# A change to a kernel

A Trainium2 kernel in raw Bass. Each change is traced through the code before it is run; then its result is given, and at the end why.

## The inputs

From the reference program:

~~~python
D_MODEL = 1024
BATCH = 1
SEQ = 1024
DEPTH = 1
CHUNK = 64
D_MIX = D_MODEL
W_GROUP = D_MIX // 4
GMLP_GROUPS = 4
GMLP_DG = W_GROUP // GMLP_GROUPS
GMLP_CHUNK = 128
DSA_HEADS = 4
DSA_HEAD_DIM = W_GROUP // DSA_HEADS
IDX_HEADS = 8
IDX_DIM = 32
DSA_TOPK = 256
DSA_QBLK = 128
POOL_GROUPS = 4
POOL_DG = W_GROUP // POOL_GROUPS
POOL_WINDOWS = (2, 4, 8, 16)
SWA_HEADS = 4
SWA_KV_HEADS = 2
SWA_HEAD_DIM = W_GROUP // SWA_HEADS
SWA_WINDOW = 128
REL_BUCKETS = 32
REL_MAX_DIST = 1024
D_FF = 2816
CONV_WIDTH = 3
EPS = 1e-6
NEG_INF = -1e30
IN_WIDTHS = (2 * W_GROUP,
             W_GROUP, W_GROUP, W_GROUP,
             IDX_HEADS * IDX_DIM, IDX_DIM, IDX_HEADS,
             W_GROUP,
             W_GROUP,
             SWA_KV_HEADS * SWA_HEAD_DIM,
             SWA_KV_HEADS * SWA_HEAD_DIM)
N_IN = (2 * W_GROUP + 3 * W_GROUP + IDX_HEADS * IDX_DIM + IDX_DIM + IDX_HEADS
        + W_GROUP + W_GROUP + 2 * SWA_KV_HEADS * SWA_HEAD_DIM)
def setup_inputs(seed: int = 0) -> dict:
    key = jax.random.key(seed)
    ks = jax.random.split(key, 20)
    def nrm(k, shape, s):
        return jax.random.normal(k, shape, jnp.float32) * s
    return {
        "x": nrm(ks[0], (BATCH, SEQ, D_MODEL), 1.0),
        "c": nrm(ks[1], (BATCH, D_MODEL), 1.0),
        "w_ada": nrm(ks[2], (DEPTH, D_MODEL, 6 * D_MODEL), 0.5 * D_MODEL ** -0.5),
        "b_ada": nrm(ks[3], (DEPTH, 6 * D_MODEL), 0.01),
        "norm1_g": 1.0 + nrm(ks[4], (DEPTH, D_MODEL), 0.02),
        "norm2_g": 1.0 + nrm(ks[5], (DEPTH, D_MODEL), 0.02),
        "w_in": nrm(ks[6], (DEPTH, D_MODEL, N_IN), D_MODEL ** -0.5),
        "gmlp_ws": nrm(ks[7], (DEPTH, GMLP_GROUPS, GMLP_CHUNK, GMLP_CHUNK), GMLP_CHUNK ** -0.5),
        "gmlp_bs": 1.0 + nrm(ks[8], (DEPTH, GMLP_GROUPS, GMLP_CHUNK), 0.02),
        "pool_w": nrm(ks[9], (DEPTH, POOL_GROUPS, POOL_DG, POOL_DG), POOL_DG ** -0.5),
        "pool_scale": 0.5 + nrm(ks[10], (DEPTH, W_GROUP), 0.1),
        "swa_sinks": nrm(ks[11], (DEPTH, SWA_HEADS), 0.5),
        "rel_bias": nrm(ks[12], (REL_BUCKETS, DSA_HEADS + SWA_HEADS), 0.5),
        "mix_out_g": 1.0 + nrm(ks[13], (DEPTH, D_MIX), 0.02),
        "w_out": nrm(ks[14], (DEPTH, D_MIX, D_MODEL), D_MIX ** -0.5),
        "ffn_w_up": nrm(ks[15], (DEPTH, D_MODEL, 2 * D_FF), D_MODEL ** -0.5),
        "ffn_conv_w": nrm(ks[16], (DEPTH, CONV_WIDTH, D_FF), CONV_WIDTH ** -0.5),
        "ffn_conv_b": nrm(ks[17], (DEPTH, D_FF), 0.01),
        "ffn_w_down": nrm(ks[18], (DEPTH, D_FF, D_MODEL), D_FF ** -0.5),
        "final_g": 1.0 + nrm(ks[19], (D_MODEL,), 0.02),
    }
def setup_inputs(seed=0):
    import zlib
    import numpy as np
    out = dict(_drawn_inputs(seed))
    spreads = {}
    factors = {'b_ada': 3.544,
     'norm1_g': 5.956,
     'norm2_g': 8.0,
     'gmlp_bs': 8.0,
     'swa_sinks': 8.0,
     'mix_out_g': 8.0,
     'ffn_conv_b': 8.0,
     'final_g': 2.83}
    for name, (base, spread) in spreads.items():
        noise = np.random.default_rng([zlib.crc32(name.encode()), seed]).standard_normal(out[name].shape)
        drawn = base * np.exp(spread * noise) if base else spread * noise
        out[name] = __import__('jax').numpy.asarray(drawn.astype(out[name].dtype))
    for name, factor in factors.items():
        out[name] = (out[name] * factor).astype(out[name].dtype)
    return out
~~~

## The kernel

This version passes the check below. Parts that the changes do not touch are left out, as marked.

~~~python
from contextlib import ExitStack
import numpy as np
import concourse.bass as bass
from concourse import mybir
F32 = mybir.dt.float32
F32R = mybir.dt.float32r
F16 = mybir.dt.float16
I32 = mybir.dt.int32
U8 = mybir.dt.uint8
ALU = mybir.AluOpType
ACT = mybir.ActivationFunctionType
AX = mybir.AxisListType.X
P = 128
D = 1024
S = 1024
KD = D // P
NBLK = S // P
HALF = 512
HB = HALF // P
# ... lines 20 to 26 left out
HEADS, HD = 4, 64
# ... lines 28 to 47 left out
    at, n = {}, 0
    for b in TOP_BLOCKS:
        at[b] = n
# ... lines 51 to 55 left out
def build(nc, a, out):
    with ExitStack() as ctx:
        def at(name, shape, offset):
            return nc.alloc_sbuf_tensor_at(name, shape, F32, offset=BASE + offset)
        def sem(name):
            return ctx.enter_context(nc.semaphore(name))
        RA, RB, RC, RD, RE, RG, RH = 0, 65536, 98304, 131072, 155648, 163840, 180736
# ... lines 63 to 68 left out
        gm = at("gm", [P, NBLK, 2 * W], RA + 24704)
        gm_sq = at("gm_sq", [P, 2, W], RA + 41088)
        y_hi = at("y_hi", [P, KD, HALF], RA)
        y_lo = at("y_lo", [P, KD, HALF], RA + 16384)
        act_hi = at("act_hi", [P, 8, HALF], RA)
        act_lo = at("act_lo", [P, 8, HALF], RA + 16384)
        x2_of = [at("x2_0", [P, KD, HALF], RA + 32768), at("x2_1", [P, KD, HALF], RD)]
        p_late = at("p_late", [P, 2, 4, P], RA + 28672)
        swa_bias = at("swa_bias", [P, HEADS, 2 * P], RA + 43136)
        swa_bias_in = at("swa_bias_in", [P, HEADS, 2 * P], RC + 24704)
        bias_0 = at("bias_0", [P, HEADS, HALF], RA + 49152)
        logit4 = at("logit4", [P, 4, HALF], RA + 57344)
        conv_in = at("conv_in", [P, 2, 2 + HALF], RA + 49152)
        conv_t = at("conv_t", [P, 2, HALF], RA + 53760)
        act_f = at("act_f", [P, 2, HALF], RA + 57856)
        fin_o = at("fin_o", [P, KD, HALF], RA + 49152)
# ... lines 85 to 94 left out
        h2_lo = at("h2_lo", [P, KD, HALF], RB + 16384)
        sum_x = at("sum_x", [P, S], RB + 8192)
        rms_x = at("rms_x", [P, S], RB + 12288)
# ... lines 98 to 103 stand in the diff
        kiwi_lo = at("kiwi_lo", [64, S], RC + 4096)
        stage = [at("stage_0", [P, S], RC + 24704), at("stage_1", [P, S], RC + 4096),
                 at("stage_2", [P, S], RC + 8192)]
        zc = [at("zc_0", [P, 16 + S], RC + 16384), at("zc_1", [P, 16 + S], RC + 20544)]
        y = at("y", [P, NBLK, D], RC)
# ... lines 109 to 114 left out
        w_ada0 = at("w_ada0", [P, 2, 2, D], RD)
        w_first = [at(f"w_first_{i}", [P, 2, KD, P], o) for i, o in enumerate((RD + 16384, RD + 24576, RG))]
# ... lines 117 to 119 left out
        w_ada1 = at("w_ada1", [P, 2, D], RE)
# ... lines 121 to 128 left out
        fbias = at("fbias", [HEADS * 2, S + P], RG + 4608)
# ... lines 130 to 132 left out
        unread_of = [nc.alloc_sbuf_tensor_at(f"unread_{i}", [P, 2, S], U8, offset=BASE + o)
                     for i, o in enumerate((RC + 28800, RG))]
        junk_late = nc.alloc_sbuf_tensor_at("junk_late", [P, 4, W], U8, offset=BASE + RG + 2048)
        w_raw = at("w_raw", [P, 2, KD, P], RH)
# ... lines 137 to 139 left out
        def small(name, shape):
            t = at(name, shape, small_at[0])
            small_at[0] += -(-4 * int(np.prod(shape[1:])) // 32) * 32
            assert BASE + small_at[0] <= 229344, small_at[0]
            return t
        ident = small("ident", [P, P])
        ws_t = small("ws_t", [P, 4, P])
# ... lines 147 to 152 stand in the diff
        ones = small("ones", [P, P])
        conv_w = small("conv_w", [P, NF, 4])
        gm_b = small("gm_b", [P, 4])
# ... lines 156 to 160 left out
        mod = small("mod", [P, 48])
        scale_g = small("scale_g", [P, 2, KD])
# ... lines 163 to 170 left out
        b_scale = small("b_scale", [P, KD])
# ... lines 172 to 186 left out
        ps = ctx.enter_context(nc.psum_tensor("ps", [P, 8, 512], F32))
        h2_t = (ps[:, 2], ps[:, 3])
        found, bound, keep = (ps[:, 7, 384 + 4 * i:388 + 4 * i] for i in range(3))
# ... lines 190 to 195 stand in the diff
        qk_dram = nc.dram_tensor("qk_dram", (2, 2 * HEADS, HD, S), F32, kind="Internal")
        def backwards(ap):
            *dims, (step, n) = ap.ap
# ... lines 199 to 202 left out
        x_loaded = [sem(f"x_loaded_{i}") for i in range(4)]
        ada_w_first = [sem(f"ada_w_first_{i}") for i in range(KD)]
        ada_w_rest = [sem(f"ada_w_rest_{i}") for i in range(2)]
# ... lines 206 to 211 stand in the diff
        mod_ready = sem("mod_ready")
        bias_row_made = sem("bias_row_made")
        bias_row_out = sem("bias_row_out")
# ... lines 215 to 218 left out
        squares_added = sem("squares_added")
# ... lines 220 to 222 left out
        rms_spread = sem("rms_spread")
        rms_kept = sem("rms_kept")
        y_turned = sem("y_turned")
        norm_scaled = sem("norm_scaled")
# ... lines 227 to 232 stand in the diff
        unit_out = sem("unit_out")
        wi_turned = sem("wi_turned")
# ... lines 235 to 317 left out
        dve_chain = sem("dve_chain")
# ... lines 319 to 327 left out
        def group_bases(h):
            n, f, res = half_base(h) + N_OUT, 0, []
            for g, nf in enumerate(GROUPS):
                res.append((g, nf, n, n + 2 * nf, f))
                n += 2 * nf + KD
                f += nf
# ... lines 334 to 339 stand in the diff
        IDLE_BANK = 5
        BY_POOL = 2
# ... lines 342 to 355 left out
        def w_of(n):
            at_ = {0: 0, 1: 1, N_FIRST: 2}.get(n)
# ... lines 358 to 363 stand in the diff
            return 2 * (b // HB) + b % 2
        def sq_bank(h, g):
# ... lines 366 to 372 left out
                                  qk_dram.ap()[part, 0:HEADS].rearrange("h d s -> d h s")[:, :, P * b:P * b + P]
                                  ).then_inc(q_loaded[b % 2], 16)
# ... lines 375 to 385 stand in the diff
                if i == 0:
                    sp.dma_start(rel[:], a["rel_bias"]).then_inc(rel_loaded, 16)
                    sp.dma_start(onehot[:], a["onehot"]).then_inc(rel_loaded, 16)
            for name, dst in (("b_ada", b_ada), ("norm_g", norm_g), ("ident", ident)):
# ... lines 390 to 411 stand in the diff
            for name, dst in (("mix_g", mix_g), ("fin_g", fin_g), ("conv_w", conv_w), ("gm_b", gm_b),
                              ("ws_t", ws_t), ("pool_c", pool_c)):
                sp.dma_start(dst[:], a[name]).then_inc(params_loaded, 16)
            sp.dma_start(sinks[:], a["sinks"].partition_broadcast(P)).then_inc(params_loaded, 16)
            sp.dma_start(pool_s[:], a["pool_s"].partition_broadcast(P)).then_inc(params_loaded, 16)
            for i in range(4, KD):
                load_ada(i)
# ... lines 419 to 421 left out
            for n in range(ADA_UNIT, N_IN):
                if n == N_FIRST:
                    sp.wait_ge(qi_stored, 64)
                if n >= N_FIRST:
# ... lines 426 to 442 left out
            def loads(first, count, h):
                with sp.Fori(0, count // 2, 1) as i:
                    for j in range(2):
                        sp.wait_ge(w_lo_ready, first + j - 1 + 2 * i)
                        sp.dma_start(w_raw[:, (first + j) % 2], w[first - N_HALF * h + j + 2 * i]
                                     ).then_inc(w_loaded[(first + j) % 2], 16)
# ... lines 449 to 479 left out
            for n in range(N_SEQ, N_SEQ + 2):
                sp.wait_ge(w_lo_ready, n - 1)
                sp.dma_start(w_raw[:, n % 2], w[0]).then_inc(w_loaded[n % 2], 16)
# ... lines 483 to 486 left out
        def _(pool):
            def w_lo_unit(slot, ready, i=None):
                pool.wait_ge(w_hi_ready, ready)
                pool.tensor_tensor(r(w_lo[:, slot]), w_raw[:, slot], w_hi[:, slot],
                                   ALU.subtract).then_inc(w_lo_ready, 1)
            def lo(n):
                hi_t, lo_t = w_of(n)
                raw = w_raw[:, n % 2]
                pool.wait_ge(w_hi_ready, n + 1)
                if n == U_KIWI:
                    raw, hi_t, lo_t = raw[:, :, 64:], hi_t[:, :, 64:], hi_t[:, :, 64:]
                pool.tensor_tensor(r(lo_t), raw, hi_t, ALU.subtract).then_inc(w_lo_ready, 1)
# ... lines 499 to 512 left out
            pool.wait_ge(w_lo_ready, N_FIRST)
# ... lines 514 to 516 left out
            def ada_products(n):
                for c in (16 + 2 * (n - ADA_UNIT), 17 + 2 * (n - ADA_UNIT)):
                    pool.wait_ge(ada_w_rest[c % 2], 16 * (n - ADA_UNIT + 1))
                    t = w_ada1[:, c % 2]
                    pool.tensor_tensor(t, t, cond[:], ALU.mult).then_inc(ada_weighted, 1)
# ... lines 522 to 528 left out
            for n in range(N_FIRST, N_IN):
# ... lines 530 to 538 left out
                if n >= U_POOL:
                    pool.wait_ge(w_lo_ready, n + 2)
                if n == U_POOL:
# ... lines 542 to 546 left out
                    pool.sem_inc(pool_summed, 1)
# ... lines 548 to 554 left out
                elif n == U_POOL + 4:
                    doubled(win_b, 4, win_a, 0)
                    doubled(win_a, 8, win_b, 64)
                    pool.sem_inc(pool_summed, 1)
# ... lines 559 to 562 left out
            pool.sem_inc(pool_ready, 1)
# ... lines 564 to 566 left out
            def masked_bias(I):
# ... lines 568 to 570 left out
                pool.tensor_tensor(bias_e[:, I % 2, 0:P * (b + 1)], backwards(bias_0[:, hd, 0:P * (b + 1)]),
                                   score[:, SC[b]:SC[b] + P * (b + 1)], ALU.add).then_inc(bias_and_mask, 1)
            def late_masked_bias(I):
# ... lines 574 to 578 left out
                pool.tensor_tensor(t, t, backwards(score[:, SC[b]:SC[b] + P * (b + 1)]), ALU.add).then_inc(bias_and_mask, 1)
# ... lines 580 to 587 left out
            for h in range(2):
# ... lines 589 to 601 left out
                for j in range(2):
                    n = nb + N_OUT + j
                    pool.wait_ge(w_hi_ready, n + 1)
                    pool.tensor_tensor(r(up_lo[j][:]), w_raw[:, n % 2], up_hi[:, j], ALU.subtract).then_inc(w_lo_ready, 1)
# ... lines 606 to 638 left out
            pool.wait_ge(rms_kept, 2)
# ... lines 640 to 643 left out
        def _(act):
            def split_hi(slot, ready_sem, ready, used):
# ... lines 646 to 648 left out
                act.activation(r(w_hi[:, slot]), w_raw[:, slot], ACT.Copy).then_inc(w_hi_ready, 1)
            def hi(n):
                rs, rv = raw_ready(n)
# ... lines 652 to 663 stand in the diff
                    act.wait_ge(squares_added, n - 1)
                act.activation(sq_x(n) if n else sum_x[:], x_sb[:, n], ACT.Square, scale=D ** -0.5).then_inc(squares_ready, 1)
# ... lines 666 to 678 stand in the diff
                    act.activation(r(hi_t(g)), h2_t[g % 2], ACT.Identity, bias=bias(g)).then_inc(norm_hi, 1)
                    after(g)
# ... lines 681 to 690 stand in the diff
            def relus(quad):
                for i in range(4 * quad, 4 * quad + 4):
                    n = DOTS[i][2]
# ... lines 694 to 699 left out
            def pool_scale(row, sums, win):
                rows = slice(row, row + 64)
                act.activation(sums[rows, 32:], sums[rows, 32:], ACT.Copy, scale=1.0 / win).then_inc(pool_scaled, 1)
            def v_evac(g):
# ... lines 704 to 706 left out
                act.activation(dst, ps[:, 4 + g % 3].rearrange("p (b c) -> p b c", b=HB), ACT.Copy).then_inc(v_out, 1)
            def stack_queries(b):
                for j, part in enumerate((0, 1, 0)):
# ... lines 710 to 712 left out
            def evac(n):
                act.wait_ge(unit_done, n + 1)
                src = ps[:, bank_of(n):bank_of(n) + 2].rearrange("p b c -> p (b c)")
                f = ACT.Copy
# ... lines 717 to 737 left out
                if U_Q <= n < U_V:
# ... lines 739 to 741 left out
                    act.activation(r(qk_hi[:]), qk_f[:], ACT.Copy).then_inc(qk_hi_ready, 1)
            def ada_sums(n):
                for c in (16 + 2 * (n - ADA_UNIT), 17 + 2 * (n - ADA_UNIT)):
                    act.wait_ge(ada_weighted, c - 15)
                    t = w_ada1[:, c % 2]
                    act.activation(t, t, ACT.Copy, accum_out=ada[:, c:c + 1]).then_inc(ada_rest_summed, 1)
# ... lines 748 to 761 left out
            for j in range(2):
                act.activation(r(ki_st[IDX_DIM * j:IDX_DIM * j + IDX_DIM]), kiwi[0:IDX_DIM], ACT.Copy).then_inc(ki_hi_ready, 1)
# ... lines 764 to 797 left out
            def gate_inputs(b):
                act.wait_ge(gm_turned, b + 1)
                act.activation(gm[:, b], ps[:, 4 + b % 2], ACT.Copy).then_inc(gm_out, 1)
# ... lines 801 to 807 left out
            def swa_probs_back(b, j):
# ... lines 809 to 812 left out
                if b == 0:
                    act.activation(swa_pt[:, j, 1::2], src[:, 1::2], ACT.Copy).then_inc(swa_probs, 1)
                else:
                    act.activation(swa_pt[:, j], src, ACT.Copy).then_inc(swa_probs, 1)
# ... lines 817 to 829 left out
            for h in range(2):
# ... lines 831 to 840 left out
                def probs_back(i, e):
# ... lines 842 to 845 left out
                    act.activation(p_t[:, e, 0:b + 1], ps[:, 1].rearrange("p (h c) -> p h c", h=4)[:, 0:b + 1],
                                   ACT.Copy).then_inc(dsa_probs, 1)
# ... lines 848 to 935 left out
                for i, g in enumerate(Y_ORDER):
                    act.wait_ge(y_turned, KD * h + i + 1)
                    act.activation(r(y_hi[:, g]), ps[:, Y_BANKS[h][i]], ACT.Copy, scale=mix_g[:, g:g + 1]).then_inc(norm_hi, 1)
                def square(g, j, J, q, bank):
                    act.wait_ge(squares_added, q - 1)
                    act.wait_ge(residual_added, J + 3)
                    act.activation(ps[:, bank + j], x2_of[h][:, g], ACT.Square, scale=D ** -0.5).then_inc(squares_ready, 1)
# ... lines 943 to 953 left out
                def split_first_up(j):
                    n = nb + N_OUT + j
                    act.wait_ge(*raw_ready(n))
                    act.activation(r(up_hi[:, j]), w_raw[:, n % 2], ACT.Copy).then_inc(w_hi_ready, 1)
# ... lines 958 to 982 left out
                def conv_input(f, row, u, done=None):
# ... lines 984 to 986 left out
                    act.activation(conv_in[:, u, 0:2], halo[:, row], ACT.Copy).then_inc(halo_in, 1)
                    act.wait_ge(halo_in, f + 1)
                    act.activation(conv_in[:, u, 2:], ps[:, u], ACT.Copy)
                    act.activation(halo[:, row], ps[:, u, HALF - 2:], ACT.Copy).then_inc(halo_out, 1)
# ... lines 991 to 997 left out
                def act_split(f, tile, u):
                    act.wait_ge(act_ready, f + 1)
                    act.activation(r(act_hi[:, tile]), act_f[:, u], ACT.Copy).then_inc(act_hi_ready, 1)
# ... lines 1001 to 1051 left out
            root(4, FIN_BANKS[1])
            for g in range(BY_POOL):
                act.activation(fin_o[:, g], x2_of[1][:, g], ACT.Copy, scale=fin_g[:, g:g + 1]).then_inc(final_scaled, 1)
            act.wait_ge(rms_spread, 6)
            act.activation(sum2[:], ps[:, 6], ACT.Copy).then_inc(rms_kept, 1)
# ... lines 1057 to 1060 left out
        def _(dve):
            def vlink(ins):
                link(dve, dve_chain, ins)
            def add_squares(n0, count, ring, acc):
                for n in range(n0, n0 + count):
                    dve.wait_ge(squares_ready, n + 1)
                    dve.tensor_tensor(acc, acc, ring[:, n % 2], ALU.add).then_inc(squares_added, 1)
                    dve.wait_ge(squares_added, n + 1)
            def root(m, blocks=HB):
                dve.wait_ge(root_ready, m + 1)
                dve.reciprocal(root_r[:, 0:blocks], root_s[:, 0:blocks]).then_inc(root_inverted, 1)
            def ada_tile(i, j):
                dve.wait_ge(ada_w_first[i], 32)
# ... lines 1074 to 1090 stand in the diff
                dve.scalar_tensor_tensor(out=r(h_lo[:, i]), in0=h_t[:, i % 2], scalar=mod[:, i:i + 1], in1=h_hi[:, i],
# ... lines 1092 to 1098 stand in the diff
                dve.tensor_tensor(r(lo_t), raw, hi_t, ALU.subtract).then_inc(w_lo_ready, 1)
            for n in range(1, KD):
                dve.wait_ge(squares_ready, n + 1)
                dve.tensor_tensor(sum_x[:], sum_x[:], sq_x(n), ALU.add).then_inc(squares_added, 2 if n == 1 else 1)
# ... lines 1103 to 1123 stand in the diff
                    ada_tile(i + 1, 0)
                rest(i)
                if i + 1 < KD:
                    ada_tile(i + 1, 1)
            dve.wait_ge(params_loaded, 16 * 8)
            def split_tiles(t0, n0, count, make, lo_t, shift):
# ... lines 1130 to 1132 left out
                for g in range(count):
# ... lines 1134 to 1139 left out
                    dve.scalar_tensor_tensor(out=r(lo_), in0=h2_t[g % 2], scalar=shift(g), in1=hi_,
                                             op0=ALU.add, op1=ALU.subtract).then_inc(norm_lo, 1)
# ... lines 1142 to 1146 left out
            dve.tensor_tensor(kiwi[:], ps[0:64, bank_of(U_KIWI):bank_of(U_KIWI) + 2].rearrange("p b c -> p (b c)"),
                              kiwi_lo[:], ALU.add).then_inc(kiwi_summed, 1)
# ... lines 1149 to 1156 left out
            def accumulate(quad):
                for i in range(4 * quad, 4 * quad + 4):
# ... lines 1159 to 1164 left out
                    else:
                        dve.wait_ge(scores_added, i)
                        dve.scalar_tensor_tensor(out=dst, in0=ps[:, 4 + i % 4, 0:n], scalar=wgt, in1=dst,
                                                 op0=ALU.mult, op1=ALU.add).then_inc(scores_added, 1)
# ... lines 1169 to 1181 left out
            def search():
                for which, blocks in enumerate(SEARCHES):
# ... lines 1184 to 1240 left out
                    dve.sem_inc(masks_ready, 1)
# ... lines 1242 to 1322 left out
            def pool_outputs(half):
                dve.wait_ge(pool_done, half + 1)
                for j in range(2):
                    b = 4 * half + 2 * j
                    ins = dve.tensor_tensor(y[:, b:b + 2, 2 * W:3 * W], ps[:, j].rearrange("p (b c) -> p b c", b=2),
# ... lines 1328 to 1346 left out
            for h in range(2):
# ... lines 1348 to 1434 left out
                if h == 0:
                    for k in range(NBLK + BEHIND + 1):
# ... lines 1437 to 1461 left out
                        if k == 3:
# ... lines 1463 to 1465 left out
                            dve.tensor_tensor(scale_g[:, 1], scale_g[:, 1], norm_g[:, 1], ALU.mult).then_inc(mod_ready, 1)
# ... lines 1467 to 1485 left out
                def column(n, o, bank, gate, q, sq=0):
                    dve.wait_ge(unit_done, n + 1)
                    dve.scalar_tensor_tensor(out=o, in0=ps[:, bank], scalar=gate, in1=o,
                                             op0=ALU.mult, op1=ALU.add).then_inc(residual_added, 1)
                    if q is not None:
                        dve.wait_ge(squares_ready, q[0] + 1)
                        dve.wait_ge(squares_added, q[0])
                        dve.tensor_tensor(sum2[:], sum2[:], ps[:, sq + q[1]], ALU.add).then_inc(squares_added, 1)
# ... lines 1494 to 1515 left out
                else:
                    root(2)
                    vlink(dve.memset(sum2[:], 0.0))
                    for g in range(KD):
                        column(nb + g, x2[:, g], 2 + g % 2, mod[:, 2 * KD + g:2 * KD + g + 1], (s0 - KD + g, g % 2))
                        if g == 0:
                            dve.wait_ge(rms_spread, 3)
                        final_norm(0, g)
                root(1 + 2 * h)
                dve.wait_ge(rms_spread, 2 + 2 * h)
# ... lines 1526 to 1531 left out
                def up(f, w_row, u, done, between=None):
                    dve.wait_ge(conv_in_ready, f + 1)
                    dve.scalar_tensor_tensor(out=ps[:, u], in0=conv_in[:, u, 1:HALF + 1],
                                             scalar=conv_w[:, w_row, 1:2], in1=ps[:, u],
                                             op0=ALU.mult, op1=ALU.add).then_inc(conv_tap_added, 1)
                    dve.wait_ge(conv_tap_added, f + 1)
                    dve.scalar_tensor_tensor(out=ps[:, u], in0=conv_in[:, u, 0:HALF],
                                             scalar=conv_w[:, w_row, 0:1], in1=ps[:, u],
                                             op0=ALU.mult, op1=ALU.add).then_inc(conv_done, 1)
# ... lines 1541 to 1582 left out
            dve.wait_ge(rms_spread, 5)
# ... lines 1584 to 1586 left out
        def _(pe):
            for signal in (halo_in, halo_out, conv_in_ready, conv_done, gelu_ready, act_ready, act_hi_ready, act_lo_ready, conv_tap_added):
                pe.sem_inc(signal, 2)
            pe.sem_inc(residual_added, 2)
            def turn_over(count, bank=IDLE_BANK):
                for _ in range(count):
# ... lines 1593 to 1600 left out
            def row_sums(count, bank, sums, blocks=HB):
                pe.wait_ge(squares_added, count)
                for t in range(blocks):
                    mm = pe.matmul(ps[:, bank, t:t + 1], sums[:, P * t:P * t + P], ones[:, 0:1], start=True, stop=True)
                mm.then_inc(mean_square, 1)
            def spread(m, bank, blocks=HB):
# ... lines 1607 to 1610 left out
                tr.then_inc(rms_spread, 1)
            def warm(count):
                for _ in range(count):
                    pe.matmul(ps[:, 4, 0:P], ones[:], ones[:], start=True, stop=True)
            pe.wait_ge(consts_set, 3)
            warm(16)
            pe.wait_ge(rel_loaded, 32)
# ... lines 1618 to 1635 stand in the diff
                            mm = pe.matmul(ps[:, bank], r(hi_t[:, kk]), r(xl(kk)), start=False,
                                           stop=(n == U_KIWI and kk == KD - 1))
                        for bank, xh, xl in in_parts(n):
                            if n != U_KIWI:
                                mm = pe.matmul(ps[:, bank], r(lo_t[:, kk]), r(xh(kk)), start=False, stop=(kk == KD - 1))
                        if kk == KD - 1:
                            mm.then_inc(unit_done, 1)
            def gemm(slot, nk, parts, ready, *waits, tiles=None, beside=None, first=None, order=None):
                hi_t, lo_t = first or (w_hi[:, slot], w_lo[:, slot])
                pe.wait_ge(w_lo_ready, ready)
                for signal, val in waits:
                    pe.wait_ge(signal, val)
                for i, kk in enumerate(order or range(nk)):
# ... lines 1649 to 1654 left out
                    for bank, xh, xl in parts:
                        mm = pe.matmul(ps[:, bank], r(lo_t[:, kk]), r(xh(kk)), start=False, stop=last_k)
                    if beside and not last_k:
                        beside(kk)
                mm.then_inc(unit_done, 1)
# ... lines 1660 to 1683 left out
            for n in range(N_FIRST, N_IN):
                if n == DOT_UNIT:
                    pe.wait_ge(unit_out, N_FIRST)
                    pe.wait_ge(kiwi_summed, 1)
                    for b in TOP_BLOCKS:
                        mm = pe.matmul(ps[:, 6, 8 * (b - 2):8 * (b - 2) + 8], kiwi[:, P * b:P * b + P],
                                       ident[0:64, WI_COL:WI_COL + IDX_HEADS], start=True, stop=True)
                    mm.then_inc(wi_turned, 1)
# ... lines 1692 to 1712 left out
            def swa_logits(b):
# ... lines 1714 to 1716 left out
                for h in (0, 2, 1, 3):
                    rows = slice(64 * (h // 2), 64 * (h // 2) + 64)
                    mm = pe.matmul(ps[:, 2 + h // 2, 2 * P * (h % 2) + c0:2 * P * (h % 2) + 2 * P],
                                   dq[rows, h % 2, P * b:P * b + P], dk[rows, P * (b - 1) + c0:P * (b + 1)],
                                   start=True, stop=True)
                mm.then_inc(swa_logits_ready, 1)
# ... lines 1723 to 1730 left out
            def swa_values(b):
# ... lines 1732 to 1735 left out
                for h in range(HEADS):
                    for c in cs:
                        mm = pe.matmul(ps[:, 7, HD * h:HD * h + HD],
                                       swa_pt[:, h // 2, 2 * (h % 2) + c], dv[:, b - 1 + c, HD * (h // 2):HD * (h // 2) + HD],
                                       start=(c == cs[0]), stop=(c == 1))
                mm.then_inc(swa_product, 1)
            def pooled(half):
# ... lines 1743 to 1747 left out
                for b in range(4 * half, 4 * half + 4):
                    for t in range(2):
                        at_ = W * (b % 2) + P * t
                        mm = pe.matmul(ps[:, (b // 2) % 2, at_:at_ + P], zc[t][:, 16 + P * b:16 + P * b + P],
                                       pool_w[:, t], start=True, stop=True)
                mm.then_inc(pool_done, 1)
# ... lines 1754 to 1773 left out
            for h in range(2):
                def logits(i):
# ... lines 1776 to 1782 left out
                    for e in range(2):
                        for part in range(2):
                            mm = pe.matmul(ps[:, 4 + e, 0:n], r(q_st[q_place(b)][:, part, 2 * t + e]),
                                           r(k_st[:, 2 * t + e, 0:n]), start=(part == 0), stop=(part == 1))
                        mm.then_inc(dsa_logits_ready, 1)
# ... lines 1788 to 1797 left out
                def values(i, e):
# ... lines 1799 to 1803 left out
                    for t in range(b + 1):
                        mm = pe.matmul(ps[:, 0, HD * hd:HD * hd + HD], p_t[:, e, t],
# ... lines 1806 to 1884 left out
                def late_logits(I):
# ... lines 1886 to 1891 left out
                    for c in range(0, n, 512):
                        w_ = min(512, n - c)
                        for part in range(2):
                            mm = pe.matmul(ps[:, 2 + c // 512, 0:w_], r(q_st[q_place(b)][:, part, hd]),
                                           r(k_st[:, hd, c:c + w_]), start=(part == 0), stop=(part == 1))
                    mm.then_inc(dsa_logits_ready, 1)
# ... lines 1898 to 1905 left out
                def late_values(I, c):
# ... lines 1907 to 1910 left out
                    for t in range(4 * c, min(4 * c + 4, b + 1)):
                        mm = pe.matmul(ps[:, 7, HD * hd:HD * hd + HD], p_late[:, c, t - 4 * c], v[:, t, HD * hd:HD * hd + HD],
                                       start=(t == 0), stop=(t == b))
                    mm.then_inc(late_valued, 1)
                def first_up(nu, F):
                    pe.wait_ge(w_lo_ready, nu + 2)
# ... lines 1917 to 1919 left out
                    for kk in range(KD):
                        pe.wait_ge(norm_lo, n0 + KD + kk + 1)
                        for j, bank in enumerate((0, 4)):
                            pe.matmul(ps[:, bank], r(up_hi[:, j, kk]), r(h2_hi[:, kk]), start=(kk == 0), stop=False)
                            pe.matmul(ps[:, bank], r(up_hi[:, j, kk]), r(h2_lo[:, kk]), start=False, stop=False)
                            mm = pe.matmul(ps[:, bank], r(up_lo[j][:, kk]), r(h2_hi[:, kk]), start=False, stop=(kk == KD - 1))
                            if kk == KD - 1:
                                mm.then_inc(unit_done, 1)
# ... lines 1928 to 1985 left out
    return np.repeat(c, 64, axis=0).astype(np.float32)
# ... lines 1987 to 1992 left out
def weight_units(w_in, w_out, w_up, w_down):
# ... lines 1994 to 1998 left out
    def unit(m):
        return m.reshape(-1, P, P).transpose(1, 0, 2)
# ... lines 2001 to 2003 left out
    index_keys = np.pad(w_in[:, 1536:1576], ((0, 0), (0, 24)))
    units = (tiles(1280, 2) + [np.concatenate([index_keys, index_keys], axis=1)] + tiles(512, 2) + tiles(768, 2) + tiles(1024, 2)
# ... lines 2006 to 2011 left out
    for nf in GROUPS:
# ... lines 2013 to 2015 left out
        if nf < KD:
            rows = np.concatenate([rows, np.zeros((P * (KD - nf), D), np.float32)], axis=0)
        units += [unit(rows[:, P * j:P * j + P]) for j in range(KD)]
        f0 += nf
    return np.ascontiguousarray(np.stack(units))
def kernel(x, c, w_ada, b_ada, norm1_g, norm2_g, w_in, gmlp_ws, gmlp_bs, pool_w, pool_scale,
# ... lines 2022 to 2025 left out
    def by_feature(vec):
        return np.asarray(vec).reshape(-1, P).T
    arrays = {
# ... lines 2029 to 2034 stand in the diff
        "conv_w": np.stack([by_feature(t) for t in (*np.asarray(ffn_conv_w)[0], np.asarray(ffn_conv_b)[0])], axis=2),
        "gm_b": np.asarray(gmlp_bs)[0].T,
        "ident": np.eye(P, dtype=np.float32),
        "ws_t": np.asarray(gmlp_ws)[0].transpose(2, 0, 1),
        "pool_w": pool_blocks(np.asarray(pool_w)[0]),
        "pool_c": pool_counts(),
        "sinks": np.asarray(swa_sinks)[0],
        "pool_s": np.asarray(pool_scale)[0],
        "rel_bias": np.asarray(rel_bias),
        "onehot": bias_onehot(),
        "fin_g": by_feature(np.asarray(final_g)),
        "w": weight_units(np.asarray(w_in)[0], np.asarray(w_out)[0], np.asarray(ffn_w_up)[0],
                          np.asarray(ffn_w_down)[0]),
    }
    arrays = {n: np.ascontiguousarray(v) for n, v in arrays.items()}
    nc = bacc.Bacc("TRN2", target_bir_lowering=False, num_devices=1)
    ins = {n: nc.dram_tensor(f"in_{n}", v.shape, F32, kind="ExternalInput").ap() for n, v in arrays.items()}
    out = nc.dram_tensor("out", (D, S), F32, kind="ExternalOutput").ap()
    build(nc, ins, out)
    res = run_bass_kernel_spmd(nc, [{f"in_{n}": v for n, v in arrays.items()}], core_ids=[0])
    return np.ascontiguousarray(res.results[0]["out"].T).reshape(1, S, D)
~~~

## The check

Each version is built for the chip and then run in the instruction-level simulator with its race detector on. The run must end, and the outputs must be finite and agree with the reference within bounds. A version can fail by a data race, a semaphore race, a deadlock, NaN or inf, wrong values, a read of memory that it has not written, or a refusal by the build. The simulator fills memory that was never written with NaN and refuses most reads of bytes that still belong to an earlier tile. The race detector takes semaphore waits and drains, with what follows from them, as order. Queue order serves between TensorE's matmuls and transposes, except in the row-tile case below; on another engine it does not order a compute instruction's write after an earlier compute instruction's read, whatever the distance. It also counts as data races, when nothing orders them, two engines on one PSUM bank and 32-partition quadrant, reads included; two matmuls from different row tiles of one tiling mode into one bank and quadrant; and two Pool instructions in which different Q7 cores both read or both write the same 16 partitions, the cores being counted from each operand's start partition. A wait on an engine's compute instruction covers its earlier compute instructions. Most reads of SBUF or PSUM bytes last written under another tensor's name are refused, padding included.

## Change 1, to the kernel above

~~~diff
--- before.py
+++ after.py
@@ -98,6 +98,8 @@
         h_t = at("h_t", [P, 2, S], RB)
         junk = at("junk", [P, 4, W], RB)
         cond = at("cond", [P, D], RB + 28672)
+        w_raw_late = [at(f"w_raw_late_{i}", [P, KD, P], RA + o) for i, o in enumerate((28672, 61440))]
+        w_ada_t = [[at(f"w_ada_t_{i}_{j}", [P, KD, P], RA + 16384 + 4096 * i + 32768 * j) for j in range(2)] for i in range(2)]
         x_sb = at("x_sb", [P, KD, S], RC)
         za_t = at("za_t", [P, 4, S], RC)
         kiwi = at("kiwi", [64, S], RC)
@@ -147,6 +149,7 @@
         pool_s = small("pool_s", [P, W])
         pool_c = small("pool_c", [P, 2, 16])
         b_ada = small("b_ada", [P, 48])
+        c_col = small("c_col", [P, KD])
         norm_g = small("norm_g", [P, 2, KD])
         mix_g = small("mix_g", [P, KD])
         fin_g = small("fin_g", [P, KD])
@@ -190,6 +193,7 @@
         found_bound = ps[:, 7, 384:392]
         def r(ap):
             return ap.bitcast(F32R)
+        c_dram = nc.dram_tensor("c_dram", (P, KD), F32, kind="Internal")
         f_dram = nc.dram_tensor("f_dram", (8, S + P), F32, kind="Internal")
         bias_rows = bass.AP(tensor=f_dram, offset=0, ap=[[1, P], [S + P, HEADS], [1, HALF]])
         qi_dram = nc.dram_tensor("qi_dram", (2, IDX_HEADS, IDX_DIM, S), F32, kind="Internal")
@@ -206,6 +210,12 @@
         consts_set = sem("consts_set")
         c_loaded = sem("c_loaded")
         cond_ready = sem("cond_ready")
+        cond_stored = sem("cond_stored")
+        cond_loaded = sem("cond_loaded")
+        ada_t_loaded = [sem(f"ada_t_loaded_{i}") for i in range(2)]
+        ada_dotted = sem("ada_dotted")
+        ada_read = sem("ada_read")
+        shift_ready = sem("shift_ready")
         ada_summed = sem("ada_summed")
         ada_weighted = sem("ada_weighted")
         ada_rest_summed = sem("ada_rest_summed")
@@ -227,6 +237,7 @@
         norm_hi = sem("norm_hi")
         norm_lo = sem("norm_lo")
         w_loaded = [sem(f"w_loaded_{i}") for i in range(2)]
+        w_late_loaded = [sem(f"w_late_loaded_{i}") for i in range(2)]
         w_hi_ready = sem("w_hi_ready")
         w_lo_ready = sem("w_lo_ready")
         unit_done = sem("unit_done")
@@ -334,6 +345,8 @@
             return res
         N_SEQ = N_IN + 2 * N_HALF
         N_FIRST = 4
+        ADA_BY_PE = 2
+        ADA_BANKS = ((6, 5), (7, 7))
         DOT_UNIT = 5
         DOT_STEPS = len(DOTS) // IDX_HEADS
         FIN_BANKS = (4, 0)
@@ -358,6 +371,8 @@
             if at_ is None:
                 return w_hi[:, n % 2], w_lo[:, n % 2]
             return w_first[at_][:, 0], w_first[at_][:, 1]
+        def raw_of(n):
+            return w_raw_late[n - 2] if n in (2, 3) else w_raw[:, n % 2]
         def bank_of(n):
             return 2 * (n if n < N_FIRST else n % 2)
         def q_place(b):
@@ -375,11 +390,13 @@
         def sq_x(n):
             return ps[:, 2 * (n % 2):2 * (n % 2) + 2].rearrange("p b c -> p (b c)")
         def raw_ready(n):
-            return w_loaded[n % 2], 16 * (n // 2 + 1)
+            if n in (2, 3):
+                return w_late_loaded[n - 2], 16
+            return w_loaded[n % 2], 16 * (n // 2 + (n < 2))
         block = ctx.enter_context(nc.Block())
         @block.sync
         def _(sp):
-            sp.dma_start(cond[:], a["c"].partition_broadcast(P)).then_inc(c_loaded, 16)
+            sp.dma_start(c_col[:], a["c"].rearrange("(p k) -> p k", k=KD)).then_inc(c_loaded, 16)
             xs = a["x"].rearrange("(k p) s -> p k s", p=P)
             for i in range(4):
                 sp.dma_start(x_sb[:, 2 * i:2 * i + 2], xs[:, 2 * i:2 * i + 2]).then_inc(x_loaded[i], 16)
@@ -390,22 +407,29 @@
                 sp.dma_start(dst[:], a[name]).then_inc(first_params_loaded, 16)
             w = a["w"].rearrange("u p k c -> u p (k c)")
             def load(n):
-                if n >= 2:
+                if n >= N_FIRST:
                     sp.wait_ge(w_lo_ready, n - 1)
-                sp.dma_start(w_raw[:, n % 2], w[n]).then_inc(w_loaded[n % 2], 16)
+                sp.dma_start(raw_of(n)[:] if n in (2, 3) else raw_of(n), w[n]).then_inc(raw_ready(n)[0], 16)
             wa = a["w_ada"].rearrange("(c p) d -> p c d", p=P)
             def load_ada(i):
-                if i >= 2:
-                    sp.wait_ge(ada_summed, 2 * (i - 1))
+                if i >= ADA_BY_PE + 2:
+                    sp.wait_ge(ada_summed, 2 * (i - ADA_BY_PE - 1))
                 for j in range(2):
                     sp.dma_start(w_ada0[:, i % 2, j], wa[:, KD * j + i]).then_inc(ada_w_first[i], 16)
+            def load_ada_t(i):
+                for j in (1, 0):
+                    sp.dma_start(w_ada_t[i][j][:], a["w_ada_t"][i, j]).then_inc(ada_t_loaded[i], 16)
+            sp.wait_ge(cond_ready, 1)
+            sp.dma_start(c_dram.ap(), c_col[:]).then_inc(cond_stored, 16)
+            load_ada_t(0)
             load(0)
             load(1)
-            load_ada(0)
-            load_ada(1)
-            load_ada(2)
+            load_ada_t(1)
             load(2)
             load(3)
+            sp.wait_ge(cond_stored, 16)
+            sp.dma_start(cond[:], c_dram.ap().rearrange("p k -> (p k)").partition_broadcast(P)).then_inc(cond_loaded, 16)
+            load_ada(2)
             load_ada(3)
             sp.wait_ge(bias_row_out, 1)
             sp.dma_start(f_dram.ap(), fbias[:]).then_inc(bias_row_stored, 16)
@@ -652,12 +676,12 @@
                 act.wait_ge(rs, rv)
                 if n > N_FIRST:
                     act.wait_ge(unit_done, n - 1)
-                act.activation(r(w_of(n)[0]), w_raw[:, n % 2], ACT.Copy).then_inc(w_hi_ready, 1)
+                act.activation(r(w_of(n)[0]), raw_of(n)[:] if n in (2, 3) else raw_of(n), ACT.Copy).then_inc(w_hi_ready, 1)
             def hi_in(n, i, step=2):
                 rs, rv = raw_ready(n)
                 split_hi(n % 2, rs, rv + 8 * step * i, n - 1 + step * i)
             act.wait_ge(c_loaded, 16)
-            act.activation(cond[:], cond[:], ACT.Silu).then_inc(cond_ready, 1)
+            act.activation(c_col[:], c_col[:], ACT.Silu).then_inc(cond_ready, 1)
             for n in range(KD):
                 act.wait_ge(x_loaded[n // 2], 16)
                 if n >= 3:
@@ -666,13 +690,11 @@
             def root(m, bank, blocks=HB):
                 act.wait_ge(mean_square, m + 1)
                 act.activation(root_s[:, 0:blocks], ps[:, bank, 0:blocks], ACT.Sqrt, bias=eps[:]).then_inc(root_ready, 1)
+            act.wait_ge(bias_row_made, 1)
+            act.activation(fbias[:].rearrange("p (a b) -> p a b", a=3), ps[0:8, 5:8, 0:384], ACT.Copy).then_inc(bias_row_out, 1)
+            root(0, 2, NBLK)
             hi(0)
             hi(1)
-            root(0, 2, NBLK)
-            act.wait_ge(rms_spread, 1)
-            act.activation(rms_x[:], ps[:, 0:2].rearrange("p b c -> p (b c)"), ACT.Copy).then_inc(rms_kept, 1)
-            act.wait_ge(bias_row_made, 1)
-            act.activation(fbias[:].rearrange("p (a b) -> p a b", a=3), ps[0:8, 5:8, 0:384], ACT.Copy).then_inc(bias_row_out, 1)
             def split_tiles(t0, n0, count, hi_t, bias, after):
                 for g in range(count):
                     act.wait_ge(norm_scaled, t0 + g + 1)
@@ -681,10 +703,14 @@
             def h_tile(g):
                 act.wait_ge(norm_scaled, g + 1)
                 act.activation(r(h_hi[:, g]), h_t[:, g % 2], ACT.Identity, bias=mod[:, g:g + 1]).then_inc(norm_hi, 1)
+            act.wait_ge(shift_ready, 1)
             h_tile(0)
+            act.activation(rms_x[:], ps[:, 0:2].rearrange("p b c -> p (b c)"), ACT.Copy).then_inc(rms_kept, 1)
             hi(2)
             hi(3)
             for g in range(1, KD):
+                if g == KD - 1:
+                    act.wait_ge(w_lo_ready, N_FIRST)
                 h_tile(g)
             act.wait_ge(bias_row_stored, 16)
             hi(N_FIRST)
@@ -1074,17 +1100,25 @@
                 t, c = w_ada0[:, i % 2, j], KD * j + i
                 dve.scalar_tensor_tensor(out=t, in0=t, scalar=1.0, in1=cond[:], op0=ALU.mult, op1=ALU.mult,
                                          accum_out=ada[:, c:c + 1]).then_inc(ada_summed, 1)
+            def scale_from_pe(i):
+                dve.wait_ge(ada_dotted, 2 * i + 1)
+                vlink(dve.scalar_tensor_tensor(out=scale_g[:, 0, i:i + 1], in0=ps[:, ADA_BANKS[i][1], 1:2],
+                                               scalar=b_scale[:, i:i + 1], in1=norm_g[:, 0, i:i + 1],
+                                               op0=ALU.add, op1=ALU.mult))
+            def shift_from_pe(i):
+                dve.wait_ge(ada_dotted, 2 * i + 2)
+                dve.tensor_tensor(mod[:, i:i + 1], ps[:, ADA_BANKS[i][0], 0:1], b_ada[:, i:i + 1], ALU.add).then_inc(shift_ready, 1)
             def shift_scale(i):
-                dve.wait_ge(ada_summed, 2 * i + 2)
+                dve.wait_ge(ada_summed, 2 * (i - ADA_BY_PE) + 2)
                 dve.tensor_tensor(mod[:, i:i + 1], ada[:, i:i + 1], b_ada[:, i:i + 1], ALU.add)
                 vlink(dve.scalar_tensor_tensor(out=scale_g[:, 0, i:i + 1], in0=ada[:, KD + i:KD + i + 1],
                                                scalar=b_scale[:, i:i + 1], in1=norm_g[:, 0, i:i + 1],
                                                op0=ALU.add, op1=ALU.mult))
-            def scaled(i):
+            def scaled(i, rms=rms_x[:]):
                 if i >= 2:
                     dve.wait_ge(norm_lo, i - 1)
                     dve.wait_ge(norm_hi, i - 1)
-                dve.scalar_tensor_tensor(out=h_t[:, i % 2], in0=x_sb[:, i], scalar=scale_g[:, 0, i:i + 1], in1=rms_x[:],
+                dve.scalar_tensor_tensor(out=h_t[:, i % 2], in0=x_sb[:, i], scalar=scale_g[:, 0, i:i + 1], in1=rms,
                                          op0=ALU.mult, op1=ALU.mult).then_inc(norm_scaled, 1)
             def rest(i):
                 dve.wait_ge(norm_hi, i + 1)
@@ -1092,7 +1126,7 @@
                                          op0=ALU.add, op1=ALU.subtract).then_inc(norm_lo, 1)
             def first_lo(n):
                 hi_t, lo_t = w_of(n)
-                raw = w_raw[:, n % 2]
+                raw = raw_of(n)[:] if n in (2, 3) else raw_of(n)
                 dve.wait_ge(w_hi_ready, n + 1)
                 if n == U_KIWI:
                     raw, hi_t, lo_t = raw[:, :, 64:], hi_t[:, :, 64:], hi_t[:, :, 64:]
@@ -1103,21 +1137,27 @@
                 dve.wait_ge(squares_added, n + 1)
             dve.wait_ge(first_params_loaded, 16 * 3)
             vlink(dve.tensor_scalar(b_scale[:], b_ada[:, KD:2 * KD], 1.0, None, ALU.add))
-            dve.wait_ge(cond_ready, 1)
-            ada_tile(0, 0)
-            ada_tile(0, 1)
             root(0, NBLK)
-            shift_scale(0)
+            scale_from_pe(0)
             first_lo(0)
-            dve.wait_ge(rms_kept, 1)
-            scaled(0)
+            dve.wait_ge(rms_spread, 1)
+            scaled(0, ps[:, 0:2].rearrange("p b c -> p (b c)"))
+            shift_from_pe(0)
             first_lo(1)
             rest(0)
+            scale_from_pe(1)
+            shift_from_pe(1)
+            dve.wait_ge(shift_ready, 2)
+            dve.sem_inc(ada_read, 1)
+            dve.wait_ge(rms_kept, 1)
+            scaled(1)
             first_lo(2)
-            ada_tile(1, 0)
             first_lo(3)
-            ada_tile(1, 1)
-            for i in range(1, KD):
+            rest(1)
+            dve.wait_ge(cond_loaded, 16)
+            ada_tile(2, 0)
+            ada_tile(2, 1)
+            for i in range(ADA_BY_PE, KD):
                 shift_scale(i)
                 scaled(i)
                 if i + 1 < KD:
@@ -1618,18 +1658,34 @@
             for i in range(3):
                 last = pe.matmul(ps[0:8, 5 + i, 0:384], rel[:], onehot[:, 384 * i:384 * i + 384], start=True, stop=True)
             last.then_inc(bias_row_made, 1)
-            warm(10)
+            for n in range(3, KD):
+                pe.wait_ge(squares_added, n)
+                warm(3)
+            def ada_dot(i, j):
+                pe.wait_ge(ada_t_loaded[i], 32)
+                for k in range(KD):
+                    mm = pe.matmul(ps[:, ADA_BANKS[i][j], j:j + 1], w_ada_t[i][j][:, k], c_col[:, k:k + 1],
+                                   start=(k == 0), stop=(k == KD - 1))
+                mm.then_inc(ada_dotted, 1)
             row_sums(KD, 2, sum_x, NBLK)
-            warm(2)
+            pe.wait_ge(bias_row_out, 1)
+            pe.wait_ge(cond_ready, 1)
+            ada_dot(0, 1)
             spread(0, 0, NBLK)
-            warm(16)
-            pe.wait_ge(bias_row_out, 1)
+            ada_dot(0, 0)
+            ada_dot(1, 1)
+            ada_dot(1, 0)
+            warm(4)
             def first_units():
                 for kk in range(KD):
                     pe.wait_ge(norm_lo, kk + 1)
                     for n in range(N_FIRST):
                         if kk == 0:
                             pe.wait_ge(w_lo_ready, n + 1)
+                            if n == 0:
+                                pe.wait_ge(rms_kept, 1)
+                            if n == 2:
+                                pe.wait_ge(ada_read, 1)
                         hi_t, lo_t = w_of(n)
                         for bank, xh, xl in in_parts(n):
                             pe.matmul(ps[:, bank], r(hi_t[:, kk]), r(xh(kk)), start=(kk == 0), stop=False)
@@ -2029,6 +2085,8 @@
         "x": np.asarray(x)[0].T,
         "c": np.asarray(c)[0],
         "w_ada": np.asarray(w_ada)[0].T,
+        "w_ada_t": np.stack([np.stack([np.asarray(w_ada)[0][:, D * j + P * i:D * j + P * i + P].reshape(P, KD, P)
+                                       for j in range(2)]) for i in range(2)]),
         "b_ada": by_feature(np.asarray(b_ada)[0]),
         "norm_g": np.stack([by_feature(np.asarray(norm1_g)[0]), by_feature(np.asarray(norm2_g)[0])], axis=1),
         "mix_g": by_feature(np.asarray(mix_out_g)[0]),
~~~

### Trace

1. Hunks in order.
- New SBUF names: `w_raw_late` at RA+28672 and RA+61440, `w_ada_t[i][j]` at RA+16384+4096i+32768j, small `c_col`; DRAM `c_dram`; new semaphores; `ADA_BY_PE`, `ADA_BANKS = ((6, 5), (7, 7))`.
- `raw_of`, `raw_ready`: units 2 and 3 get their own buffers and semaphores.
- SP: `c` goes to `c_col`, is stored after Silu to `c_dram`, and is broadcast into `cond`; loads are reordered.
- ACT: Silu on `c_col`; the `fbias` copy (banks 5 to 7) moves first; the `rms_x` copy (banks 0, 1) moves behind `h_tile(0)`; new waits on `shift_ready` and `w_lo_ready`.
- DVE: `scale_from_pe`, `shift_from_pe` read banks 5, 6, 7; `scaled(0)` reads banks 0, 1 directly; the loop starts at 2.
- PE: new warm loop on bank 4, `ada_dot`, waits on `rms_kept` and `ada_read`.
- Host: `w_ada_t`.

2. SBUF bytes. Each new [P, 8, 128] fp32 tile is 4096 bytes. `w_ada_t` occupies RA+16384, 20480, 49152 and 53248; `w_raw_late` occupies 28672..32768 and 61440..65536. The six are disjoint and end at RB. Each is written by its own DMA before it is read. `bias_0` (RA+49152) overlaps `w_ada_t[0][1]` and `w_ada_t[1][1]`; its load lies in lines left out. The placement of `h_hi` and `h_lo` is left out as well. `c_col` adds 32 bytes.

3. `raw_ready` counts. n=0 gives 16·(0+1)=16 on `w_loaded[0]`; n=1 gives 16 on `w_loaded[1]`; n=4 gives 16·2=32, the second load of slot 0 now that unit 2 counts elsewhere; n=5 gives 32. `load(4)` waits `w_lo_ready` >= 3, which covers `first_lo(0)`, the last reader of slot 0. The counts agree.

4. The `cond` round trip. `c_col[p, k]` = c[8p+k]; the store waits `cond_ready` 1; the broadcast waits `cond_stored` 16 and reads `"p k -> (p k)"`, which restores the order of c. DVE waits `cond_loaded` 16 before `ada_tile(2, 0)`. Host `w_ada_t[i, j]` is a [1024, 128] slice reshaped to (P, KD, P), so row 8p+k sits at [p, k], matching `c_col`. j=0 is the shift block, j=1 the scale block, as in `wa[:, KD * j + i]`.

5. `ada_summed`. `ada_tile(2, ·)` gives 2; `shift_scale(2)` waits 2·0+2=2; `shift_scale(7)` waits 12, the total of six tiles. `load_ada(4)` waits 2·(4−2−1)=2, freeing slot 0 from tile 2; `load_ada(7)` waits 8, tile 5. Later waits on the old total of 16, if any, are not printed.

6. `ada_dotted`. PE order: (0,1) into bank 5 gives 1, (0,0) into bank 6 gives 2, (1,1) into bank 7 column 1 gives 3, (1,0) into bank 7 column 0 gives 4. `scale_from_pe(0)` waits 1, `shift_from_pe(0)` waits 2, `scale_from_pe(1)` waits 3, `shift_from_pe(1)` waits 4. The values match the columns. The ACT read of `ps[0:8, 5:8, 0:384]` is closed by `pe.wait_ge(bias_row_out, 1)` ahead of the first dot. The two groups in bank 7 run one after the other; by the Trainium skill, page "PSUM — Partial Sum Buffer", the second start clears bits and keeps data, so column 1 survives.

7. Does `scale_from_pe(1)` share bank 7 with a running matmul? It reads `ps[:, 7, 1:2]` after `ada_dotted` >= 3. `ada_dot(1, 0)` follows at once, its only wait being `ada_t_loaded[1]` 32, and writes `ps[:, 7, 0:1]` on all 128 partitions. An order from the write to the read would need DVE to wait on a PE signal issued after count 4. Before this read DVE waits: `root_ready`, `ada_dotted` 1, 2, 3, `rms_spread` 1, `w_hi_ready` 1 and 2, `norm_hi` 1. `rms_spread` comes from `spread(0, 0, NBLK)`, before the later dots. `norm_hi` 1 comes from `h_tile(0)`, behind `shift_ready` 1, which carries `ada_dotted` 2 only. PE waits on no DVE signal before `ada_dot(1, 0)`. The same skill page states that different columns of one bank and quadrant still collide between two engines. A PE write and a DVE read of bank 7 are unordered: a data race in the check's terms.

8. Banks 5 and 6. `scale_from_pe(0)` reads bank 5 while PE works on banks 0, 1, 6, 7, 4; `shift_from_pe(0)` reads bank 6 while PE works on 7 and 4. `first_units` reaches banks 4, 5 at n=2 after `pe.wait_ge(ada_read, 1)`, which follows `dve.wait_ge(shift_ready, 2)` and so covers all four reads. Closed.

9. Banks 0, 1. The squares ring: n=6 uses banks 0, 1; `row_sums` waits `squares_added` 8, so `spread` follows those reads. `scaled(0)` reads after `rms_spread` 1. The ACT copy to `rms_x` follows `h_tile(0)`'s wait `norm_scaled` 1, so the DVE and ACT reads are ordered, and that wait carries `rms_spread` 1. PE overwrites at n=0 after `rms_kept` 1. `scaled(1)` waits `rms_kept` 1 before reading `rms_x`. `scaled(0)` has one PSUM tensor input, which is legal.

10. Bank 2. `root(0, 2, NBLK)` on ACT reads it after `mean_square` 1; `first_units` n=1 writes after `norm_lo` 1, which follows `norm_hi` from a later ACT instruction. Closed by that chain.

11. `mod` writes. `h_tile(0)` waits `shift_ready` 1. `h_tile(1)` waits `norm_scaled` 2 from `scaled(1)`, issued after `shift_ready` 2. `rest(0)` reads `mod[:, 0:1]` after `norm_hi` 1, which carries `shift_ready` 1. All ordered.

12. Deadlock? ACT: Silu, squares, `bias_row_made`, `mean_square`, `hi(0)`, `hi(1)`, `shift_ready`. SP issues `load_ada_t(0)`, `load(0)`, `load(1)`, `load_ada_t(1)`, `load(2)`, `load(3)` with only `cond_ready` ahead. DVE: `root`, dot 1, `first_lo(0)`, spread, dot 2, `first_lo(1)`, `rest(0)`, dots 3 and 4. PE's dots need no DVE signal except through `spread`, whose waits are left out; `root(0, NBLK)` on DVE precedes `scale_from_pe(0)`. `ada_read` is raised before DVE needs anything from `first_units`. `act.wait_ge(w_lo_ready, N_FIRST)` is met by `first_lo(3)`. The warm loop waits `squares_added` 3 to 7, all reached. No cycle in the printed lines.

13. Weighing. Counts, layouts and values hold, and no deadlock appears. The one fault shown by the printed lines is step 7: the DVE read of bank 7 column 1 after `ada_dotted` 3 and the eight matmuls of `ada_dot(1, 0)` into bank 7 column 0 have no semaphore path between them on any schedule. The overlaps left open in step 2 cannot be judged. The forecast is a PSUM bank conflict reported as a data race.

Verdict before the run: it fails with a data race (chance of passing: 7 in 100).

### Result

The version failed with a data race.

~~~text
PsumBankConflict: PSUM bank conflict (core 0): DVE READ(ps) and the earlier PE WRITE(ps) both use PSUM bank 7, partitions 0-31, and nothing orders them: the earlier instruction is PE instruction #82 and engine DVE is only synchronized with PE instructions through #74.
Prior Instruction I-6085 :  PE Matmult out=[dt.float32@ps_set+3584:[[4096, 128], [1, 1]]] in=[dt.float32@c_col_143_set+7:[[8, 128], [1, 1]], dt.float32@w_ada_t_1_0_94_set+896:[[1024, 128], [1, 128]]] start_tensor_calc=False stop_tensor_calc=True tile_size=(128, 128) tile_position=(0, 0)  update:S[ada_dotted]++1
Current Instruction I-3406 : DVE TensorScalarPtr wait:S[ada_dotted]>=3 out=[dt.float32@scale_g_156_set+1:[[16, 128], [1, 1]]] in=[dt.float32@ps_set+3585:[[4096, 128], [1, 1]], dt.float32@b_scale_165_set+1:[[8, 128], [1, 1]], dt.float32@norm_g_144_set+1:[[16, 128], [1, 1]]] op0=AluOpType.add reverse0=False op1=AluOpType.mult reverse1=False apply_transpose=False is_tensor_scalar_addr=False is_scalar_tensor_tensor=True is_tensor_tensor_scan=False negate_second_output=False  update:S[dve_chain]++1
~~~

## Trying a fix

Step 7 found it: I-3406 is the bank 7 read in `scale_from_pe(1)`, synchronized only through PE #74, while PE #82 is the last matmul of `ada_dot(1, 0)`. That read must wait for `ada_dotted` 4; the waiting line in `scale_from_pe` can supply this without another bank.

~~~diff
--- before.py
+++ after.py
@@ -1102,5 +1102,5 @@
                                          accum_out=ada[:, c:c + 1]).then_inc(ada_summed, 1)
             def scale_from_pe(i):
-                dve.wait_ge(ada_dotted, 2 * i + 1)
+                dve.wait_ge(ada_dotted, 3 * i + 1)
                 vlink(dve.scalar_tensor_tensor(out=scale_g[:, 0, i:i + 1], in0=ps[:, ADA_BANKS[i][1], 1:2],
                                                scalar=b_scale[:, i:i + 1], in1=norm_g[:, 0, i:i + 1],
~~~

The wait becomes 1 for i=0 and 4 for i=1, so both bank 7 groups finish before the read. PE reaches count 4 without a DVE signal beyond those behind `spread`, so no printed cycle arises. A fault behind the first remains possible: Pool reads `cond` in `ada_products` with no printed wait on `cond_loaded`, and its order likely rests on left-out lines. Passing is the likelier outcome. Chance of passing: 79 in 100.

The patched version passed the check.

The pass confirms the cause: the one changed wait orders the read after all the bank 7 matmuls. It cures the fault and gives up only an overlap of `scale_from_pe(1)` with `ada_dot(1, 0)`. The forecast's "without a DVE signal beyond those behind `spread`" holds only if it takes in the waits on `squares_added` in the warm loop and `row_sums`, which all come before `spread`. Its doubt about Pool's `cond` read rested on left-out lines. The patched version was not run on a chip.

## Why change 1 failed

The deciding rule is the check's: two engines on one PSUM bank and 32-partition quadrant need an order, even on different columns. The Trainium skill, page "PSUM — Partial Sum Buffer", states the same of the hardware. Before the change `shift_scale` took these sums from `ada`, written by DVE itself, so no PE write met those reads.

A chip is exposed too: where the read overlaps those matmuls, that page gives a `PSUM_COLLISION` error, status 1004, and mostly wrong read data. Whether they overlap in time on a chip is not run.

The trace in hindsight. Step 7 decided it, and the counts of step 6 recount correctly.

Step 7, "PE waits on no DVE signal before `ada_dot(1, 0)`", is false: PE waits on `squares_added`, raised by DVE, at 3 to 7 in the warm loop and 8 in `row_sums`. These increments precede the read, so the finding stands. Its "would need DVE to wait on a PE signal issued after count 4" is false too: the increment to 4 sits on the last matmul, so a wait for 4 itself is enough, as the patch shows. Its list of DVE's waits before the read is incomplete: it leaves out `squares_ready`, `squares_added`, `first_params_loaded` and `dve_chain`, none of which orders the read after `ada_dot(1, 0)`. Step 12, "need no DVE signal except through `spread`", is false for the same waits.

Steps 2, 5 and 12 left doubts on left-out lines (`bias_0` load, old `ada_summed` total, `spread`'s waits); the patched version differs only in the `ada_dotted` wait and passes, which settles them for the check. Steps 8 to 10 took the banks of `first_units` from `bank_of`; `in_parts` is left out.

To carry over. When two matmul results share a PSUM bank and quadrant, check that a reader on another engine is ordered against every matmul into that bank and quadrant, not only after the one that wrote its own column: either the reader waits for the later matmuls, or they wait for the read. With a per-index bank table such as `ADA_BANKS`, evaluate the wait formula for each entry.
